# A change to a kernel

A Trainium2 kernel in Tile. Each change is traced through the code before it is run; then its result is given, and at the end why.

## The inputs

From the reference program:

~~~python
D_MODEL = 1024
BATCH = 1
SEQ = 512
DEPTH = 1
CONV_WIDTH = 512
CONV_KERNEL = 31
N_HEADS = 8
QK_NOPE_DIM = 64
QK_ROPE_DIM = 32
V_HEAD_DIM = 64
Q_LORA_RANK = 384
KV_LORA_RANK = 256
ROPE_THETA = 10000.0
Q_BLOCK = 128
QK_HEAD_DIM = QK_NOPE_DIM + QK_ROPE_DIM
MLA_WIDTH = N_HEADS * V_HEAD_DIM
D_FF = 2816
FFN_KERNEL = 3
N_BRANCHES = 2
NORM_EPS = 1e-6
IN_SPLITS = (2 * CONV_WIDTH, Q_LORA_RANK, KV_LORA_RANK, QK_ROPE_DIM, N_BRANCHES * D_MODEL)
D_IN = 2 * CONV_WIDTH + Q_LORA_RANK + KV_LORA_RANK + QK_ROPE_DIM + N_BRANCHES * D_MODEL
ATT_HEADS = 8
ATT_HEAD_DIM = 128
KV_LATENT = 256
IDX_HEADS = 8
IDX_DIM = 64
TOPK_MAX = 256
ATT_SCALE = ATT_HEAD_DIM ** -0.5
INDEX_SCALE = (IDX_HEADS ** -0.5) * (IDX_DIM ** -0.5)
DN_HEADS = 8
DN_DK = 128
DN_DV = 128
CONV_WIDTH_2 = 4
CHUNK = 64
N_GROUPS = 4
EXPERTS_PER_GROUP = 8
N_EXPERTS = N_GROUPS * EXPERTS_PER_GROUP
EXPERT_TOPK = 2
EXPERT_FF = 512
MOE_BLOCK = 128
LN_EPS = 1e-5
RMS_EPS = 1e-6
N_IN = sum(COL_SIZES)
def setup_inputs(seed=0):
    out = dict(first_inputs(seed))
    for name, value in second_inputs(seed + 1).items():
        if name != "x":
            out[name + "_2"] = value
    return out
def setup_inputs(seed=0):
    import zlib
    import numpy as np
    out = dict(_drawn_inputs(seed))
    spreads = {}
    factors = {'norm1_g': 4.662,
     'conv_dw_b': 3.056,
     'conv_ln_g': 4.217,
     'conv_ln_b': 4.872,
     'b_conv_out': 3.364,
     'q_norm_g': 8.0,
     'kv_norm_g': 8.0,
     'norm2_g': 3.224,
     'ffn_dw_b': 3.06,
     'b_ada_2': 3.941,
     'kv_norm_g_2': 8.0,
     'dn_norm_g_2': 26.552}
    for name, (base, spread) in spreads.items():
        noise = np.random.default_rng([zlib.crc32(name.encode()), seed]).standard_normal(out[name].shape)
        drawn = base * np.exp(spread * noise) if base else spread * noise
        out[name] = jnp.asarray(drawn.astype(out[name].dtype))
    for name, factor in factors.items():
        out[name] = (out[name] * factor).astype(out[name].dtype)
    return out
~~~

## The kernel

This version passes the check below. Parts that the changes do not touch are left out, as marked.

~~~python
import math
from contextlib import ExitStack
import numpy as np
import concourse.bacc as bacc
import concourse.bass as bass
import concourse.tile as tile
from concourse import mybir
from concourse.bass_utils import run_bass_kernel_spmd
from concourse.masks import make_identity
from concourse._compat import with_exitstack
F32 = mybir.dt.float32
F32R = mybir.dt.float32r
I32 = mybir.dt.int32
AF = mybir.ActivationFunctionType
ALU = mybir.AluOpType
AX = mybir.AxisListType
S = 512
D = 1024
P = 128
NT = S // P
ND = D // P
CONV_W = 512
CONV_K = 31
MLA_H = 8
D_FF = 2816
NFF = D_FF // P
EPS = 1e-6
def rope_consts():
    j = np.arange(P) % 16
    inv = (1.0 / (np.float32(10000.0) ** (np.arange(0, 32, 2, dtype=np.float32) / np.float32(32.0)))).astype(np.float32)
    b = (np.arange(P) // 16) % 8
    ph_q = np.where(b % 4 < 2, 0.25, 0.0)
    ph_k = np.array([0.25, 0.25, 0.25, -0.25, 0.5, 0.0, 0.0, 0.0])[b]
    two_pi = 2.0 * np.pi
    return np.stack([inv[j], ph_q, ph_q * two_pi, ph_k, ph_k * two_pi], axis=1).astype(np.float32)
# ... lines 36 to 38 left out
def tile_model(ctx: ExitStack, tc: tile.TileContext, A: dict, out: bass.AP, tap=None, stop=99):
    nc = tc.nc
    V, SC, PE, GP, SY = nc.vector, nc.scalar, nc.tensor, nc.gpsimd, nc.sync
    cpool = ctx.enter_context(tc.tile_pool(name="cpool", bufs=1))
    spool = ctx.enter_context(tc.tile_pool(name="spool", bufs=1))
    xpool = ctx.enter_context(tc.tile_pool(name="xpool", bufs=1))
    dense, panels = ctx.enter_context(ExitStack()), ctx.enter_context(ExitStack())
    pool = dense.enter_context(tc.tile_pool(name="pool", bufs=1, side="left"))
    wpool = panels.enter_context(tc.tile_pool(name="wpool", bufs=1, side="right"))
    psum = ctx.enter_context(tc.tile_pool(name="psum", bufs=1, space=bass.MemoryType.PSUM))
    NCH = 45
    cnt = [0]
    def nm(s):
        cnt[0] += 1
        return f"{s}_{cnt[0]}"
    def ch(s="ch"):
        return pool.tile([P, S], F32, tag="ch", name=nm(s), bufs=NCH)
    def pp(tag, s="pp"):
        return xpool.tile([P, D], F32, tag=tag, name=nm(s), bufs=4)
    def halves(t):
        return t[:, :S], t[:, S:]
    def small(n, s="sm", bufs=24, dt=F32):
        assert n <= 32
        return spool.tile([P, 32], dt, tag="small", name=nm(s), bufs=bufs)[:, :n]
    def mm(s="mm"):
        return psum.tile([P, S], F32, tag="mm", name=nm(s), bufs=4)
    def acc(s="acc"):
        return psum.tile([P, S], F32, tag="acc", name=nm(s), bufs=4)
    def r(ap):
        return ap.bitcast(F32R)
    def split(src, scale=None, tag=None):
        hi, lo = halves(pp(tag, "hl")) if tag else (ch("hi"), ch("lo"))
        split_to(hi, lo, src, scale)
        return r(hi), r(lo)
    def split_to(hi, lo, src, scale=None):
        if scale is None:
            SC.copy(r(hi), src)
            V.tensor_tensor(r(lo), src, hi, ALU.subtract)
        else:
            SC.activation(r(hi), src, AF.Copy, scale=scale)
            V.scalar_tensor_tensor(r(lo), src, scale, hi, ALU.mult, ALU.subtract)
    def wtile(tag, bufs):
        return wpool.tile([P, 1024], F32, tag=tag, name=nm(tag), bufs=bufs)
    def wraw():
        return wtile("wraw", 6)
    def wload(src, kc, n):
        v = wraw()[:, : kc * n]
        SY.dma_start(v.rearrange("p (k n) -> p k n", k=kc), src)
        return wsplit(v, kc, n)
    def wsplit(v, kc, n):
        wh = wtile("wh", 3)[:, : kc * n]
        wl = wtile("wl", 3)[:, : kc * n]
        split_to(wh, wl, v)
        f = lambda t: r(t).rearrange("p (k n) -> p k n", k=kc)
        return f(wh), f(wl)
    def mm3(ps, wh, wl, xh, xl, start, stop):
        PE.matmul(ps, lhsT=wh, rhs=xh, start=start, stop=False)
        PE.matmul(ps, lhsT=wh, rhs=xl, start=False, stop=False)
        PE.matmul(ps, lhsT=wl, rhs=xh, start=False, stop=stop)
    def proj_T(ps, w, c0, xs, cols=P):
        wh, wl = w
        n = len(xs)
        for k in range(n):
            mm3(ps, wh[:, k, c0 : c0 + cols], wl[:, k, c0 : c0 + cols], xs[k][0], xs[k][1], k == 0, k == n - 1)
    def col_T(wv, c0, xs, s="pc"):
        ps = mm(s)
        proj_T(ps, wload(wv[:, :, c0 : c0 + P], len(xs), P), 0, xs)
        return ps
    def kview(w):
        return w.rearrange("(k p) n -> p k n", p=P)
    ident = cpool.tile([P, P], F32, name="ident")
    make_identity(nc, ident)
    ones = cpool.tile([P, P], F32, name="ones")
    V.memset(ones, 1.0)
    eps_col = cpool.tile([P, 1], F32, name="eps_col")
    V.memset(eps_col, EPS)
    iota_i = spool.tile([P, 256], I32, name="iota_i")
    GP.iota(iota_i, pattern=[[1, 256]], base=0, channel_multiplier=0)
    iota = cpool.tile([P, 256], F32, name="iota")
    V.tensor_copy(iota, iota_i)
    sbase = cpool.tile([P, 32], F32, name="sbase")
    V.tensor_scalar(sbase, iota[:, :32], 64.0, None, ALU.mult)
    rc = cpool.tile([P, 5], F32, name="rc")
    SY.dma_start(rc, A["rope_consts"])
    x_sb = [xpool.tile([P, D], F32, tag="xres", name=nm("x"), bufs=4) for t in range(NT)]
# ... lines 124 to 126 left out
    def cols_group(items, name):
        stg = pool.tile([P, P], F32, tag="stg", name=nm("stg"), bufs=2)
# ... lines 129 to 137 left out
        c = cpool.tile([P, n], F32, name=f"cols_{name}")
# ... lines 139 to 141 left out
    def rows(ap):
        return ap.rearrange("o (c p) -> (o c) p", p=P)
# ... lines 144 to 148 left out
    col = cols_done
    def rstd_of(dst, src, n, eps=EPS, newton=True):
        SC.activation(dst, src, AF.Ln, scale=1.0 / n, bias=eps_col)
        SC.activation(dst, dst, AF.Exp, scale=-0.5)
        if newton:
            vh, a = ch("nvh"), ch("na")
            V.tensor_scalar(vh, src, -0.5 / n, -0.5 * eps, ALU.mult, ALU.add)
            V.tensor_tensor(a, dst, dst, ALU.mult)
            V.tensor_tensor(a, a, vh, ALU.mult)
            V.scalar_tensor_tensor(dst, a, 1.5, dst, ALU.add, ALU.mult)
    def rsqrt_col(src, scale, eps):
        v, y, a = small(1, "rsv"), small(1, "rsy"), small(1, "rsa")
        V.tensor_scalar(v, src, scale, eps, ALU.mult, ALU.add)
        V.tensor_scalar(y.bitcast(I32), v.bitcast(I32), 1, None, ALU.logical_shift_right)
        V.tensor_scalar(y.bitcast(I32), y.bitcast(I32), -1, 0x5F3759DF, ALU.mult, ALU.add)
        V.tensor_scalar(v, v, -0.5, None, ALU.mult)
        for _ in range(3):
            V.tensor_scalar(a, y, y, v, ALU.mult, ALU.mult)
            V.scalar_tensor_tensor(y, a, 1.5, y, ALU.add, ALU.mult)
        return y
    def row_rstd(xt):
        ss = small(2, "ss")
        for i in range(2):
            junk = ch("junk")
            SC.activation(junk, xt[:, i * S : (i + 1) * S], AF.Square, accum_out=ss[:, i : i + 1])
        V.tensor_tensor(ss[:, 0:1], ss[:, 0:1], ss[:, 1:2], ALU.add)
        return rsqrt_col(ss[:, 0:1], 1.0 / D, EPS)
    def rms_transpose(xt, gcol):
        diags = []
        for t in range(NT):
            rstd = row_rstd(xt[t])
            dg = pool.tile([P, P], F32, tag="diag", name=nm("diag"), bufs=6)
            V.tensor_scalar(dg, ident, rstd, None, ALU.mult)
            diags.append(dg)
        res = []
# ... lines 184 to 203 left out
    def lora(c0, n, name):
        tiles = []
        for i in range(n):
            ps = col_T(wk, c0 + i * P, h1, "lora")
            t = ch("lora")
            SC.copy(t, ps)
            tiles.append(t)
        return tiles
# ... lines 212 to 219 left out
        res = []
# ... lines 221 to 228 left out
    pos_i = pool.tile([P, S], I32, tag="ch", name=nm("pos_i"), bufs=NCH)
# ... lines 230 to 237 left out
    MAGIC = 12582912.0
    PI_LO = 3.1415925
    def trig(turn, rad):
        k = ch("trk")
        V.tensor_scalar(k, ang, float(1.0 / (2 * math.pi)), turn, ALU.mult, ALU.add)
        V.tensor_scalar(k, k, MAGIC, -MAGIC, ALU.add, ALU.add)
        t = ch("trt")
        V.scalar_tensor_tensor(t, k, -C1, ang, ALU.mult, ALU.add)
        V.scalar_tensor_tensor(t, k, -C2, t, ALU.mult, ALU.add)
        V.scalar_tensor_tensor(t, k, -C3, t, ALU.mult, ALU.add)
        V.tensor_scalar(t, t, rad, PI_LO, ALU.add, ALU.min)
        V.tensor_scalar(t, t, -PI_LO, None, ALU.max)
        SC.activation(t, t, AF.Sin)
        return t
    cs_q = trig(rc[:, 1:2], rc[:, 2:3])
    cs_k = trig(rc[:, 3:4], rc[:, 4:5])
    rawk = pool.tile([P, 256], F32, tag="rawk", name="rawk", bufs=1)
# ... lines 255 to 272 left out
    def gate_panel(i):
        ps = col_T(wk, 1696 + i * P, h1, "gates")
        if i >= 8:
            t = ch("sgate")
        else:
            if i % 2 == 0:
                gpair.extend(halves(pp("pb", "sgate")))
            t = gpair[i]
        SC.activation(t, ps, AF.Sigmoid)
        sgates.append(t)
    uc = []
    def conv_chunk(c):
        u = us[c]
        a = uu[c][1]
        SC.activation(a, u, AF.Identity, scale=dww[:, 15 * 4 + c : 15 * 4 + c + 1], bias=col["conv_dw_b"][:, c : c + 1])
        uc.append(a)
        for j in range(CONV_K):
            if j == 15:
                continue
            s = j - 15
            lo, hi = max(0, -s), S - max(0, s)
            yield lambda j=j, lo=lo, hi=hi, s=s: V.scalar_tensor_tensor(
                a[:, lo:hi], u[:, lo + s : hi + s], dww[:, j * 4 + c : j * 4 + c + 1], a[:, lo:hi], ALU.mult, ALU.add)
    def conv_gen():
        for c in range(4):
            yield from conv_chunk(c)
    cg = conv_gen()
    def conv_some(n):
        for _ in range(n):
            f = next(cg, None)
            if f is None:
                return
            f()
# ... lines 306 to 311 left out
    ATT = 96 ** -0.5
# ... lines 313 to 332 left out
    for pair in range(4):
# ... lines 334 to 349 left out
        for e in range(2):
# ... lines 351 to 363 left out
            for qt in range(NT):
# ... lines 365 to 374 left out
                dg = pool.tile([P, P], F32, tag="diag", name=nm("diag"), bufs=6)
# ... lines 376 to 427 left out
    def out_N(w, acts, K, evac, kbase=0):
        wv = kview(w)
        for half in range(2):
# ... lines 431 to 441 left out
            for t in range(NT):
                evac(t, half, accs[t])
    def add_res(t, half, ps):
        xs = x_sb[t][:, half * 512 : (half + 1) * 512]
        V.tensor_tensor(xs, xs, ps, ALU.add)
# ... lines 447 to 451 left out
    dram = ctx.enter_context(tc.tile_pool(name="dram", bufs=1, space=bass.MemoryType.DRAM))
    mod_d = dram.tile([48, P], F32, name="mod_d")
    mod_row = mod_d.rearrange("(o c) p -> o (c p)", o=1)
    def mod_gen():
        cond = cpool.tile([P, ND], F32, name="cond")
# ... lines 457 to 459 left out
        def finish():
            n, a = pend.pop(0)
            sl = slice(n * S, (n + 1) * S)
            ps = acc("mod")
            PE.matmul(ps[0:1, :], lhsT=ones[:, 0:1], rhs=a, start=True, stop=True)
            row = ch("mrow")
            SY.dma_start(row[0:1, :], A["b_ada_2"][0:1, sl])
            V.tensor_tensor(row[0:1, :], ps[0:1, :], row[0:1, :], ALU.add)
            SY.dma_start(mod_row[:, sl], row[0:1, :])
        for n in range(12):
            sl = slice(n * S, (n + 1) * S)
            a = ch("moda")
            for half in range(4):
                rv = pp("pa", "wada").rearrange("p (k n) -> p k n", k=2)
                SY.dma_start(rv, wada[:, half * 2 : half * 2 + 2, sl])
                for j in range(2):
                    k = half * 2 + j
                    if k == 0:
                        V.tensor_scalar(a, rv[:, j, :], cond[:, 0:1], None, ALU.mult)
                    else:
                        V.scalar_tensor_tensor(a, rv[:, j, :], cond[:, k : k + 1], a, ALU.mult, ALU.add)
                if half == 0 and len(pend) > 1:
                    finish()
                if half % 2:
                    yield
            pend.append((n, a))
        while pend:
            finish()
    for k in range(3):
# ... lines 489 to 494 left out
    for c in range(NFF):
        next(modg, None)
        ys = []
        for g in range(2):
# ... lines 499 to 506 left out
        V.tensor_tensor(ys[0], ys[0], ys[1], ALU.mult)
        act.append(split(ys[0], tag="pb" if c % (NFF // 2) < 4 else None))
        if len(act) == NFF // 2:
            out_N(A["w_ffn_down"][0], act, NFF // 2, add_res, kbase=c + 1 - NFF // 2)
            act = []
    for _ in modg:
        pass
    if stop <= 5:
        tap("xb", x_sb)
# ... lines 516 to 521 left out
    def brow(ap, s="brow"):
        ts = [ch(s), ch(s)]
        for i in range(2):
            SY.dma_start(ts[i], ap[:, i * S : (i + 1) * S].partition_broadcast(P))
        return ts
    gf = brow(A["norm_f_g"].rearrange("(o d) -> o d", o=1))
    for t in range(NT):
        rstd = row_rstd(x_sb[t])
        for i in range(2):
            xs = x_sb[t][:, i * S : (i + 1) * S]
            V.scalar_tensor_tensor(xs, xs, rstd, gf[i], ALU.mult, ALU.mult)
    def modulated_T(xt, scc, shc):
        for c in range(ND):
            ps = mm("tr")
            for t in range(NT):
                PE.transpose(ps[:, t * P : (t + 1) * P], xt[t][:, c * P : (c + 1) * P], ident)
            f = ch("hf")
            V.tensor_scalar(f, ps, scc[:, c : c + 1], shc[:, c : c + 1], ALU.mult, ALU.add)
            yield f
    h = [split(f) for f in modulated_T(x_sb, sc1, sh1)]
    if stop <= 6:
        tap("x2", x_sb); tap("hb2", [a[0].bitcast(F32) for a in h]); tap("hb2l", [a[1].bitcast(F32) for a in h])
        return
    w2 = kview(A["w_in_2"][0])
    rawx = wraw()[:, : ND * 88]
    rx = rawx.rearrange("p (k n) -> p k n", k=ND)
    SY.dma_start(rx[:, :, 0:72], w2[:, :, 1792:1864])
    SY.dma_start(rx[:, :, 72:88], w2[:, :, 4936:4952])
    wx = wsplit(rawx, ND, 88)
    psx = mm("px")
    proj_T(psx[:88, :], wx, 0, h, cols=88)
# ... lines 553 to 560 left out
    wabN = cpool.tile([P, NT, 24], F32, name="wabN")
    V.tensor_copy(wabN, psv)
    widx = cpool.tile([P, NT, 8], F32, name="widx")
# ... lines 564 to 570 left out
    big = cpool.tile([P, S], F32, name="big")
    GP.memset(big, 0.0)
    GP.affine_select(big, big, pattern=[[-1, S]], compare_op=ALU.is_ge, fill=-1e30, base=384, channel_multiplier=1)
    smask = [big[:, 384:512]]
    iscs = []
    for t in range(1, NT):
# ... lines 577 to 579 left out
        for hh in range(8):
            rows_ = slice((hh % 2) * 64, (hh % 2) * 64 + 64)
            ps = mm("isc")
            PE.matmul(ps[:, :nk], lhsT=qidx[hh // 2][rows_, t * P : (t + 1) * P], rhs=kidx[rows_, :nk], start=True, stop=True)
            rel = ch("rel")
            SC.activation(rel[:, :nk], ps[:, :nk], AF.Relu)
            prev = big[:, 384 - t * P : 512] if hh == 0 else isc[:, :nk]
            V.scalar_tensor_tensor(isc[:, :nk], rel[:, :nk], widx[:, t, hh : hh + 1], prev, ALU.mult, ALU.add)
    def topk_gen():
        for t in range(1, NT):
# ... lines 590 to 592 left out
            for i in range(16):
                m8 = small(8, "m8")
                src = isc if i == 0 else work
                V.max(m8, src)
                V.match_replace(work, m8, src, -3e38)
                yield
            V.tensor_tensor(work, work, isc, ALU.not_equal)
            V.tensor_scalar(work, work, -1.0, 1e30, ALU.add, ALU.mult)
# ... lines 601 to 605 left out
    def topk_some(n):
        for _ in range(n):
            if next(topk, 1) is not None:
                return
    if stop <= 7:
        for _ in topk:
            pass
        return
    def gates2(c0):
        res = []
        for i in range(8):
            ps = col_T(w2, c0 + i * P, h, "g2")
            g = ch("g2")
            SC.activation(g, ps, AF.Sigmoid)
            res.append(g)
        return res
    def branch(wname, acts, gat, add=None):
        wv = kview(A[wname][0])
        for c in range(8):
            ps = col_T(wv, c * P, acts, "br")
            V.tensor_tensor(gat[c], ps, gat[c], ALU.mult)
            if add is not None:
                V.tensor_tensor(gat[c], gat[c], add[c], ALU.add)
    y_d = dram.tile([(32 + 15) * 64, D], F32, name="y_d")
    zt = ch("zt")
    GP.memset(zt, 0.0)
    for hf in range(2):
        SY.dma_start(y_d[15 * P :, hf * S : (hf + 1) * S].rearrange("(a p) n -> p a n", p=64),
                     zt[:64, :].rearrange("p (o n) -> p o n", o=1).to_broadcast([64, 17, S]))
    def cst(n, name):
        return cpool.tile([P, n], F32, name=name)
# ... lines 637 to 663 left out
    upper = cst(P, "upper")
    GP.memset(upper, 1.0)
    GP.affine_select(upper, upper, pattern=[[1, P]], compare_op=ALU.is_ge, fill=0.0, base=0, channel_multiplier=-1)
    ub = cpool.tile([P, P], mybir.dt.bfloat16, name="ub")
    ob = cpool.tile([P, P], mybir.dt.bfloat16, name="ob")
    V.tensor_tensor(ub, upper, ident, ALU.subtract)
    V.tensor_copy(ob, ones)
    ps = mm("G")
    PE.matmul(ps[:, 0:32], lhsT=upper, rhs=gd, start=True, stop=True)
    PE.matmul(ps[:, 32:64], lhsT=ones, rhs=gd, start=True, stop=True)
    G, ktail, glast, neG = cst(32, "G"), cst(32, "ktail"), cst(32, "glast"), cst(32, "neG")
    V.tensor_copy(G, ps[:, 0:32])
# ... lines 676 to 683 left out
    capT = cst(P, "capT")
    GP.memset(capT, 0.0)
    GP.affine_select(capT, capT, pattern=[[1, P]], compare_op=ALU.is_ge, fill=-1e30, base=0, channel_multiplier=-1)
    lmask = []
    for m in (16, 32, 64):
        mk = cst(P, f"lm{m}")
        GP.memset(mk, 1.0)
        v3 = mk.rearrange("p (b e j) -> p b e j", e=2, j=m)
        if m < 64:
            GP.affine_select(v3, v3, pattern=[[-2 * m, P // (2 * m)], [0, 2], [0, m]], compare_op=ALU.is_ge, fill=0.0, base=0, channel_multiplier=1)
            GP.affine_select(v3, v3, pattern=[[2 * m, P // (2 * m)], [0, 2], [0, m]], compare_op=ALU.is_ge, fill=0.0, base=m - 1, channel_multiplier=-1)
        else:
            GP.affine_select(mk, mk, pattern=[[0, P]], compare_op=ALU.is_ge, fill=0.0, base=m - 1, channel_multiplier=-1)
        GP.memset(v3[:, :, 0, :], 0.0)
        lmask.append(mk)
    cols_group([("conv_w_2", A["conv_w_2"][0].rearrange("k (c p) -> (k c) p", p=P))], "cw2")
    cw = col["conv_w_2"]
    dng = col["dn_norm_g_2"]
    IMG = 4 * 16512
    def img(name):
        t_ = dram.tile([2 * IMG // P, P], F32, name=name)
        return t_.rearrange("a b -> (a b)")
    def img_rows(im, e):
        return bass.AP(im.tensor, im.offset + e * IMG, [[P, P], [16512, NT], [1, P]])
    def img_diag(im):
        return bass.AP(im.tensor, im.offset, [[2064, 64], [P, 16], [1, 16]])
# ... lines 710 to 714 left out
    mb = lambda mk: mk.rearrange("p (o c) -> p o c", o=1).to_broadcast([P, NT, P])
    cs = [slice(t * P, (t + 1) * P) for t in range(NT)]
    def dn_front(hh):
        tiles = []
# ... lines 719 to 729 left out
        for y, sc_ in ((k, 1.0), (q, P ** -0.5)):
            sq, rstd = ch("sq"), ch("rstd")
            SC.activation(sq, y, AF.Square)
            ps = mm("ssq")
            PE.matmul(ps, lhsT=ones, rhs=sq, start=True, stop=True)
            rstd_of(rstd, ps, 1, EPS, newton=False)
            V.scalar_tensor_tensor(y, y, sc_, rstd, ALU.mult, ALU.mult)
        ps = mm("Grow")
        for t in range(NT):
            cidx = t * 8 + hh
            PE.matmul(ps[:, cs[t]], lhsT=gd[:, cidx : cidx + 1].to_broadcast([P, P]), rhs=upper, start=True, stop=True)
        eG, dT = ch("eG"), ch("dT")
        SC.activation(eG, ps, AF.Exp)
# ... lines 743 to 748 left out
        for t in range(NT):
            PE.matmul(ps[:, cs[t]], lhsT=k[:, cs[t]], rhs=k[:, cs[t]], start=True, stop=True)
        for t in range(NT):
            cidx = t * 8 + hh
# ... lines 753 to 755 left out
        for t in range(NT):
            PE.matmul(ps[:, cs[t]], lhsT=k[:, cs[t]], rhs=q[:, cs[t]], start=True, stop=True)
        V.tensor_tensor(qk, ps, dT, ALU.mult)
        V.tensor_tensor(q, q, eG, ALU.mult)
# ... lines 760 to 771 left out
    def dn_diag(g):
# ... lines 773 to 776 left out
        SY.dma_start(b16(Dg), img_diag(bimg[i2]))
        GP.memset(X, 0.0)
        GP.memset(X[:, 0:256:17], 1.0)
        for i in range(1, 16):
            L = b16(Dg)[:, 0:i, i]
            Xv = X.rearrange("p (r c) -> p c r", r=16)[:, 0:i, 0:i]
            pv = pr[:, : i * i].rearrange("p (c j) -> p c j", c=i)
            V.tensor_tensor(pv, Xv, L.rearrange("p (o j) -> p o j", o=1).to_broadcast([64, i, i]), ALU.mult)
            V.tensor_reduce(X[:, i * 16 : i * 16 + i], pv, axis=AX.X, op=ALU.add, negate=True)
        SC.copy(b16(XT), X.rearrange("p (a b) -> p b a", a=16))
        SY.dma_start(img_diag(simg[i2]), b16(X))
        SY.dma_start(img_diag(stimg[i2]), b16(XT))
        res = []
        for e in range(2):
            St, ST = ch("S"), ch("ST")
            SY.dma_start(b4(St), img_rows(simg[i2], e))
            SY.dma_start(b4(ST), img_rows(stimg[i2], e))
            res.append((St, ST))
        return res
    def dn_levels(B, St, ST):
        for lv in range(3):
# ... lines 798 to 800 left out
            for t in range(NT):
                PE.matmul(ps[:, cs[t]], lhsT=Bm[:, cs[t]], rhs=St[:, cs[t]], start=True, stop=True)
            SC.copy(Pm, ps)
            ps2 = acc("SPT")
            for t in range(NT):
                PE.matmul(ps2[:, cs[t]], lhsT=Pm[:, cs[t]], rhs=ST[:, cs[t]], start=True, stop=True)
            if lv < 2:
                ps1 = acc("SP")
                for t in range(NT):
                    PE.matmul(ps1[:, cs[t]], lhsT=ST[:, cs[t]], rhs=Pm[:, cs[t]], start=True, stop=True)
                V.tensor_tensor(St, St, ps1, ALU.subtract)
            V.tensor_tensor(ST, ST, ps2, ALU.subtract)
            yield
    def dn_steps(hh, o, q, k, vr, kr, qk, B, ST):
        state = None
        for t in range(NT):
            cidx = t * 8 + hh
            cc = slice(cidx, cidx + 1)
            ps = acc("step")
            wk_ = ch("step")
            rr, vn = wk_[:, cs[0]], wk_[:, cs[1]]
            if t > 0:
                PE.matmul(ps[:, cs[0]], lhsT=k[:, cs[t]], rhs=state, start=True, stop=True)
                V.scalar_tensor_tensor(rr, ps[:, cs[0]], neG[:, cc], vr[:, cs[t]], ALU.mult, ALU.add)
            else:
                rr = vr[:, cs[t]]
            PE.matmul(ps[:, cs[1]], lhsT=ST[:, cs[t]], rhs=rr, start=True, stop=True)
            V.tensor_scalar(vn, ps[:, cs[1]], beta[:, cc], None, ALU.mult)
            if t < NT - 1:
                PE.matmul(ps[:, cs[2]], lhsT=kr[:, cs[t]], rhs=vn, start=True, stop=True)
                ns = wk_[:, cs[2]]
                if t == 0:
                    V.tensor_copy(ns, ps[:, cs[2]])
                else:
                    V.scalar_tensor_tensor(ns, state, glast[:, cc], ps[:, cs[2]], ALU.mult, ALU.add)
            if t > 0:
                PE.matmul(ps[:, cs[3]], lhsT=state, rhs=q[:, cs[t]], start=True, stop=False)
            PE.matmul(ps[:, cs[3]], lhsT=vn, rhs=qk[:, cs[t]], start=t == 0, stop=True)
            SC.copy(o[:, cs[t]], ps[:, cs[3]])
            state = wk_[:, cs[2]]
            yield
    def dn_out(hh, o):
        ps = col_T(w2, 4952 + hh * P, h, "z")
        z = ch("z")
        SC.activation(z, ps, AF.Silu)
        sq, rstd = ch("sq"), ch("rstd")
        SC.activation(sq, o, AF.Square)
        ps = mm("ssq")
        PE.matmul(ps, lhsT=ones, rhs=sq, start=True, stop=True)
        rstd_of(rstd, ps, P, EPS, newton=False)
        V.scalar_tensor_tensor(o, o, dng, rstd, ALU.mult, ALU.mult)
        V.tensor_tensor(o, o, z, ALU.mult)
    oD = [None] * 8
    for g in range(4):
# ... lines 855 to 861 left out
        for _ in range(3):
            for x in lv:
                next(x)
        steps = []
        for e, hh in enumerate(heads):
# ... lines 867 to 870 left out
        for _ in range(NT):
            for x in steps:
                next(x)
        for hh in heads:
            dn_out(hh, oD[hh])
# ... lines 876 to 879 left out
    merged2 = gates2(7000)
    oDs = [split(o, tag="pb" if i < 4 else None) for i, o in enumerate(oD)]
    branch("w_br_dn_2", oDs, merged2)
    ckv = []
# ... lines 884 to 890 left out
    vN = []
    for half in range(2):
        raw = wraw()
        wuvv = A["w_uv_2"][0][half * 4 : half * 4 + 4].rearrange("h (k p) d -> p k h d", p=P)
        for k in range(2):
            SY.dma_start(raw[:, k * S : (k + 1) * S].rearrange("p (h d) -> p h d", h=4), wuvv[:, k])
# ... lines 897 to 907 left out
    for hh in range(8):
# ... lines 909 to 920 left out
        for t in range(NT):
            nk = (t + 1) * P
            ps = mm("s2")
            PE.matmul(ps[:, :nk], lhsT=q[:, cs[t]], rhs=kT[:, :nk], start=True, stop=True)
            p = ch("p2")
            mx = small(1, "mx")
# ... lines 927 to 931 left out
            dg = pool.tile([P, P], F32, tag="diag", name=nm("diag"), bufs=6)
# ... lines 933 to 935 left out
        for kt in range(NT):
            ps = acc("pT2")
            for t in range(kt, NT):
                PE.matmul(ps[:, cs[t]], lhsT=ex[t][0][:, cs[kt]], rhs=ex[t][1], start=True, stop=True)
            pT = ch("pT2")
            if kt % 2 == 0:
                SC.copy(pT[:, kt * P :], ps[:, kt * P :])
            else:
                V.tensor_copy(pT[:, kt * P :], ps[:, kt * P :])
            PE.matmul(po[:, kt * P :], lhsT=vN[(hh // 4) * NT + kt][:, (hh % 4) * P : (hh % 4 + 1) * P], rhs=pT[:, kt * P :],
                      start=kt == 0, stop=kt == NT - 1)
        oA.append(split(po, tag="pa" if hh < 4 else "pb"))
    if stop <= 8:
        tap("yatt", [a[0].bitcast(F32) for a in oA]); tap("yattl", [a[1].bitcast(F32) for a in oA])
# ... lines 950 to 953 left out
    ALPHA = 2.0 ** 0.25
    NE, CAP = 32, 64
    NOV = 15
# ... lines 957 to 959 left out
    for i in range(2):
# ... lines 961 to 965 left out
        V.tensor_tensor(hg[i], hg[i], lg[i], ALU.mult)
    wr = ch("wr")[:, : ND * 36].rearrange("p (k n) -> p k n", k=ND)
    SY.dma_start(wr[:, :, 0:4], kview(A["w_route_grp_2"][0]))
    SY.dma_start(wr[:, :, 4:36], kview(A["w_route_exp_2"][0]))
    bns = [small(12, "bn", dt=F32) for _ in range(NT)]
    def add_res2(t, half, ps):
        xs = x_sb[t][:, half * S : (half + 1) * S]
        y = ch("y")
        V.tensor_tensor(y, ps, gt1[half], ALU.mult)
        V.scalar_tensor_tensor(xs, xs, ALPHA, y, ALU.mult, ALU.add)
        V.bn_stats(bns[t][:, half * 6 : half * 6 + 6], xs)
    def ln_cols(st):
        mv = small(2, "mv")
        V.bn_aggr(mv, st.rearrange("p (a b) -> p a b", a=2))
        return mv[:, 0:1], rsqrt_col(mv[:, 1:2], 1.0, 1e-5)
    def ln_apply(dst, src, mean, rstd, g, b):
        V.scalar_tensor_tensor(dst, src, mean, g, ALU.subtract, ALU.mult)
        V.scalar_tensor_tensor(dst, dst, rstd, b, ALU.mult, ALU.add)
    wo2 = kview(A["w_out_2"][0])
    accs = [acc("on") for _ in range(NT)]
    for k0 in range(0, ND, 2):
        wh, wl = wload(wo2[:, k0 : k0 + 2, 0:S], 2, S)
        for k in range(2):
            for t in range(NT):
                ah, al = (a[:, cs[t]] for a in ms[k0 + k])
                mm3(accs[t], ah, al, wh[:, k, :], wl[:, k, :], k0 + k == 0, k0 + k == ND - 1)
    for t in range(NT):
        add_res2(t, 0, accs[t])
    wo_hl = []
    for k0 in range(0, ND, 2):
        v = wraw()
        SY.dma_start(v.rearrange("p (k n) -> p k n", k=2), wo2[:, k0 : k0 + 2, S:])
# ... lines 998 to 1003 left out
    def norm_h(t):
        lnc.append(ln_cols(bns[t]))
        hrow = [ch("hrow"), ch("hrow")]
        for i in range(2):
            ln_apply(hrow[i], x_sb[t][:, i * S : (i + 1) * S], *lnc[t], hg[i], hb[i])
        hm.append(hrow)
    def logits(t):
        hT = []
        for q in range(2):
            ps = mm("hT")
            for j in range(4):
                PE.transpose(ps[:, cs[j]], hm[t][q][:, cs[j]], ident)
            f = ch("hT")
            if q == 0:
                V.tensor_copy(f, ps)
            else:
                SC.copy(f, ps)
            hT.append(f)
        for c in range(ND):
            PE.matmul(plv[:, t, :], lhsT=hT[c // 4][:, cs[c % 4]], rhs=wr[:, c, :], start=c == 0, stop=c == ND - 1)
    for t in range(NT):
        ps = acc("on")
        for k in range(ND):
            ah, al = (a[:, cs[t]] for a in ms[k])
            wh, wl = wo_hl[k // 2]
            mm3(ps, ah, al, wh[:, k % 2, :], wl[:, k % 2, :], k == 0, k == ND - 1)
        add_res2(t, 1, ps)
        norm_h(t)
# ... lines 1032 to 1034 left out
    if stop <= 11:
        for t in range(NT):
            for i in range(2):
                xs = x_sb[t][:, i * S : (i + 1) * S]
                ln_apply(xs, xs, *lnc[t], lg[i], lb[i])
        tap("x3", x_sb)
        return
    panels.close()
    ep1 = ctx.enter_context(tc.tile_pool(name="ep1", bufs=1, side="right", reuse_waits="tile"))
    N1 = 12
    def rt(n, name, dt=F32, keep=False):
        if keep:
            return cpool.tile([P, NT, n], dt, name="r_" + name)
        return ch(name).bitcast(dt)[:, : NT * n].rearrange("p (t n) -> p t n", t=NT)
    def bc(ap, n):
        return ap.to_broadcast([P, NT, n])
    lg_ = rt(36, "lgt")
    V.tensor_copy(lg_, plv)
    def argmax(src, n, oh, name):
        mx, ix = rt(1, name + "m"), rt(1, name + "i")
        io = iota.rearrange("p (o n) -> p o n", o=1)[:, :, :n].to_broadcast([P, NT, n])
        V.tensor_reduce(mx, src, axis=AX.X, op=ALU.max)
        V.tensor_tensor(oh, src, bc(mx, n), ALU.is_lt)
        V.scalar_tensor_tensor(oh, oh, 64.0, io, ALU.mult, ALU.add)
        V.tensor_reduce(ix, oh, axis=AX.X, op=ALU.min)
        V.tensor_tensor(oh, io, bc(ix, n), ALU.is_equal)
        return mx
# ... lines 1062 to 1065 left out
    V.tensor_scalar(pen, goh, -1.0, 3e38, ALU.add, ALU.mult)
    m32 = rt(NE, "m32")
    for t in range(NT):
        V.tensor_tensor(m32[:, t, :].rearrange("p (g e) -> p g e", g=4), lg_[:, t, 4:36].rearrange("p (g e) -> p g e", g=4),
                        pen[:, t, :].rearrange("p (g o) -> p g o", o=1).to_broadcast([P, 4, 8]), ALU.add)
    E = [rt(NE, "E0"), rt(NE, "E1")]
    m1 = argmax(m32, NE, E[0], "a")
    V.scalar_tensor_tensor(m32, E[0], -3.4e38, m32, ALU.mult, ALU.add)
    m2 = argmax(m32, NE, E[1], "b")
    Mb = cpool.tile([P, NT, NE], mybir.dt.bfloat16, name="Mb")
    V.tensor_tensor(Mb, E[0], E[1], ALU.add)
    ps = mm("rank")
    rk = ps[:, : NT * NE].rearrange("p (t n) -> p t n", t=NT)
    pc = ps[:, NT * NE : (NT + 1) * NE]
    for t in range(NT):
        PE.matmul(pc, lhsT=ob, rhs=Mb[:, t, :], start=t == 0, stop=t == NT - 1)
    for t in range(NT):
        for t2 in range(t + 1):
            PE.matmul(rk[:, t, :], lhsT=ub if t2 == t else ob, rhs=Mb[:, t2, :], start=t2 == 0, stop=t2 == t)
    ge, gs, e2 = rt(4, "ge"), rt(1, "gs"), rt(1, "e2")
    gate1, gate2 = rt(1, "gate1", keep=True), rt(1, "gate2", keep=True)
    V.tensor_tensor(ge, gl, bc(gm, 4), ALU.subtract)
    SC.activation(ge, ge, AF.Exp)
    V.tensor_tensor(e2, m2, m1, ALU.subtract)
    SC.activation(e2, e2, AF.Exp)
    nbi = ch("nbi").bitcast(I32)[:, :NE]
    nb = ch("nb")[:, :NE]
    V.tensor_scalar(nb, pc, -1.0, 0.0, ALU.add, ALU.max)
    V.tensor_copy(nbi, nb)
    V.tensor_scalar(nbi, nbi, 6, None, ALU.arith_shift_right)
    V.tensor_copy(nb, nbi)
    oend = [nb, ch("oe0")[:, :NE], ch("oe1")[:, :NE]]
    cur = 0
    for i, sft in enumerate((1, 2, 4, 8, 16)):
        nxt = 1 + i % 2
        V.tensor_copy(oend[nxt][:, :sft], oend[cur][:, :sft])
        V.tensor_tensor(oend[nxt][:, sft:], oend[cur][:, sft:], oend[cur][:, : NE - sft], ALU.add)
        cur = nxt
    oe = oend[cur]
    obase = ch("obase")[:, :NE]
    V.tensor_tensor(obase, oe, nb, ALU.subtract)
    V.tensor_scalar(obase, obase, float(CAP), float(NE * CAP - CAP), ALU.mult, ALU.add)
    V.tensor_tensor(obase, obase, sbase, ALU.subtract)
    rankf, rowt = rt(NE, "rankf"), rt(NE, "rowt")
    V.tensor_copy(rankf, rk)
    b3 = lambda x: x.rearrange("p (o n) -> p o n", o=1).to_broadcast([P, NT, NE])
    V.tensor_scalar(rowt, rankf, float(CAP), None, ALU.is_ge)
    V.tensor_tensor(rowt, rowt, b3(obase), ALU.mult)
    V.tensor_tensor(rowt, rowt, rankf, ALU.add)
    V.tensor_tensor(rowt, rowt, b3(sbase), ALU.add)
    rowf = cpool.tile([P, 2, NT], F32, name="rowf")
    rows_i = cpool.tile([P, 2, NT], I32, name="rows_i")
    rj = rt(NE, "rj")
    for j in range(2):
        V.tensor_tensor(rj, rowt, E[j], ALU.mult)
        V.tensor_reduce(rowf[:, j, :], rj, axis=AX.X, op=ALU.add)
    V.tensor_copy(rows_i, rowf)
    V.tensor_reduce(gs, ge, axis=AX.X, op=ALU.add)
# ... lines 1124 to 1128 left out
    ovi = cpool.tile([1, 16], I32, name="ovi")
    ovf = cpool.tile([1, 16], F32, name="ovf")
    ovc = ch("ovc")[0:1, : NOV * NE].rearrange("p (b e) -> p b e", b=NOV)
    V.tensor_tensor(ovc, oe[0:1, :].rearrange("p (o e) -> p o e", o=1).to_broadcast([1, NOV, NE]),
                    iota[0:1, :NOV].rearrange("p (b o) -> p b o", o=1).to_broadcast([1, NOV, NE]), ALU.is_le)
    V.tensor_reduce(ovf[:, 0:NOV], ovc, axis=AX.X, op=ALU.add)
    V.tensor_scalar(ovf[:, 0:NOV], ovf[:, 0:NOV], float(NE - 1), None, ALU.min)
    V.tensor_copy(ovf[:, 15:16], oe[0:1, NE - 1 : NE])
    V.tensor_copy(ovi, ovf)
    hN = []
    for t in range(NT):
        hh_, hl_ = pp("pa", "hNh"), pp("pb", "hNl")
        for i in range(2):
            split_to(hh_[:, i * S : (i + 1) * S], hl_[:, i * S : (i + 1) * S], hm[t][i])
        hN.append((r(hh_), r(hl_)))
    for t in range(NT):
        for i in range(2):
            xs = x_sb[t][:, i * S : (i + 1) * S]
            ln_apply(xs, xs, *lnc[t], lg[i], lb[i])
            if stop > 12:
                V.tensor_scalar(xs, xs, ALPHA, None, ALU.mult)
    if stop <= 12:
        tap("lg", [lg_.rearrange("p a b -> p (a b)")]); tap("gate", [gate1.rearrange("p a b -> p (a b)"), gate2.rearrange("p a b -> p (a b)")])
        tap("rows", [rows_i[:, j, :] for j in range(2)]); tap("ovi", [ovi])
        return
    dense.close()
    ep2 = ctx.enter_context(tc.tile_pool(name="ep2", bufs=1, side="left", reuse_waits="tile"))
    N2 = 2
    nraw = [0]
    def eraw(loop=False):
        i = nraw[0] % (N1 + N2)
        if loop:
            i = N1
        else:
            nraw[0] += 1
        if i < N1:
            return ep1.tile([P, D], F32, tag="eraw", name=nm("eraw"), bufs=N1)
        return ep2.tile([P, D], F32, tag="eraw2", name=nm("eraw"), bufs=N2)
    gt2 = ep2.tile([P, D], F32, name="gt2")
    SY.dma_start(gt2, mod_row[:, 5 * D : 6 * D].partition_broadcast(P))
    V.tensor_scalar(gt2, gt2, 1.0, None, ALU.add)
    def onehot(rel, n, weights=None):
        oh = ep2.tile([P, NT * 256], F32, tag="oh", name=nm("oh"), bufs=1)
        ov = oh[:, : NT * n].rearrange("p (t n) -> p t n", t=NT)
        for t in range(NT):
            o1 = ep2.tile([P, 256], F32, tag="oh1", name=nm("oh1"), bufs=2)[:, :n]
            if weights is None:
                V.tensor_scalar(o1, iota[:, :n], rel[:, t : t + 1], None, ALU.is_equal)
                V.scalar_tensor_tensor(r(ov[:, t, :]), iota[:, :n], rel[:, NT + t : NT + t + 1], o1, ALU.is_equal, ALU.add)
            else:
                V.tensor_scalar(o1, iota[:, :n], rel[:, t : t + 1], weights[0][:, t, :], ALU.is_equal, ALU.mult)
                V.tensor_scalar(ov[:, t, :], iota[:, :n], rel[:, NT + t : NT + t + 1], weights[1][:, t, :], ALU.is_equal, ALU.mult)
                V.tensor_tensor(ov[:, t, :], ov[:, t, :], o1, ALU.add)
        return ov
    def gather(rel, ne):
        n = ne * CAP
        ov = onehot(rel, n)
        xs = ep2.tile([P, ND * 512], F32, tag="xs", name=nm("xs"), bufs=2)
        xv = xs[:, : ND * 2 * n].rearrange("p (c e s j) -> p c e s j", c=ND, e=ne, s=2)
        for c in range(ND):
            ps = mm("xg")
            for s_ in range(2):
                for t in range(NT):
                    PE.matmul(ps[:, s_ * n : (s_ + 1) * n], lhsT=hN[t][s_][:, c * P : (c + 1) * P], rhs=r(ov[:, t, :]),
                              start=t == 0, stop=t == NT - 1)
            pv = ps[:, : 2 * n].rearrange("p (s e j) -> p e s j", s=2, e=ne)
            if c % 2 == 0:
                SC.copy(r(xv[:, c]), pv)
            else:
                V.tensor_copy(r(xv[:, c]), pv)
        return r(xs[:, : ND * 2 * n]).rearrange("p (c e n) -> p c e n", c=ND, e=ne)
    def ew(src, n, q, loop=False):
        raw = eraw(loop)
        SY.dma_start(raw.rearrange("p (k n) -> p k n", k=n), src.rearrange("(k p) n -> p k n", p=P)[:, q * n : (q + 1) * n, :])
        return raw
    def gate_up(wg, wu, xs, res, raws=(), loop=False):
        acts = []
        for m, w in ((0, wg), (1, wu)):
            ps = mm("gu")
            for q in range(4):
                raw = raws[4 * m + q] if raws else ew(w, 2, q, loop)
                wh = ep2.tile([P, D], F32, tag="ewh", name=nm("ewh"), bufs=3)
                wl = ep2.tile([P, D], F32, tag="ewl", name=nm("ewl"), bufs=3)
                split_to(wh, wl, raw)
                for k in range(2):
                    lh = xs[:, 2 * q + k, :]
                    PE.matmul(ps, lhsT=lh, rhs=r(wh)[:, k * 512 : (k + 1) * 512], start=q == 0 and k == 0, stop=False)
                    PE.matmul(ps, lhsT=lh, rhs=r(wl)[:, k * 512 : (k + 1) * 512], start=False, stop=q == 3 and k == 1)
                if q < 3:
                    yield
            tmp = ep2.tile([P, 512], F32, tag="eh", name=nm("et"), bufs=6)
            g = ep2.tile([P, 512], F32, tag="eh", name=nm("eg"), bufs=6)
            SC.copy(tmp[:CAP, :], ps[CAP:, :])
            V.tensor_tensor(g[:CAP, :], ps[:CAP, :], tmp[:CAP, :], ALU.add)
            if m == 0:
                SC.activation(g[:CAP, :], g[:CAP, :], AF.Silu)
            acts.append(g)
            if m == 0:
                yield
        g, u = acts
        V.tensor_tensor(g[:CAP, :], g[:CAP, :], u[:CAP, :], ALU.mult)
        ps = mm("hT")
        for c in range(4):
            PE.transpose(ps[:, c * CAP : (c + 1) * CAP], g[:CAP, c * P : (c + 1) * P], ident[:CAP, :CAP])
        hT = ep2.tile([P, 4 * CAP], F32, tag="ehT", name=nm("ehT"), bufs=2)
        V.tensor_copy(hT, ps[:, : 4 * CAP])
        res.append(hT)
    def down(wd, hT, y, raws=(), loop=False):
        pys = [acc("py"), acc("py")]
        for c in range(4):
            raw = raws[c] if raws else ew(wd, 1, c, loop)
            for half in range(2):
                PE.matmul(pys[half][:CAP, :], lhsT=hT[:, c * CAP : (c + 1) * CAP], rhs=raw[:, half * 512 : (half + 1) * 512], start=c == 0, stop=c == 3)
                yield
        for half in range(2):
            hs = slice(half * S, (half + 1) * S)
            V.tensor_tensor(y[:, hs], pys[half][:CAP, :], gt2[:CAP, hs], ALU.mult)
    def run(*gens):
        gens = [g for g in gens if g is not None]
        while gens:
            gens = [g for g in gens if next(g, 1) is None]
    wg, wu, wd = A["w_gate_2"][0], A["w_up_2"][0], A["w_down_2"][0]
    rflat = rowf.rearrange("p j t -> p (j t)")
    def rel_cols(base):
        rel = small(8, "rel")
        V.tensor_scalar(rel, rflat, -float(base), None, ALU.add)
        return rel
    def ytile():
        return ep2.tile([P, D], F32, tag="ey", name=nm("ey"), bufs=2)
    relv = cpool.tile([P, 8], F32, name="relv")
    V.tensor_scalar(relv, rflat, -float(NE * CAP), None, ALU.add)
    raws0 = [ew(w, 2, q) for w in (wg[0], wu[0]) for q in range(4)]
    n_ov = nc.values_load(ovi[0:1, 15:16], min_val=0, max_val=NOV)
    with tc.For_i(0, n_ov, 1) as ib:
        ei = nc.values_load(ovi[0:1, bass.ds(ib, 1)], engines=(mybir.EngineType.SP,), min_val=0, max_val=NE - 1)
        dyn = lambda w: w[bass.ds(ei, 1)].rearrange("o k n -> (o k) n")
        xo = gather(relv, 1)
        hT = []
        run(gate_up(dyn(wg), dyn(wu), xo[:, :, 0, :], hT, loop=True))
        yo = ytile()
        run(down(dyn(wd), hT[0], yo[:CAP, :], loop=True))
        SY.dma_start(y_d[bass.ds(ib * CAP + NE * CAP, CAP), :], yo[:CAP, :])
        V.tensor_scalar(relv, relv, -float(CAP), None, ALU.add)
    xg = gather(rel_cols(0), 4)
    prev = None
    for e in range(NE):
        if e % 2 == 0:
            y = ytile()
        if e and e % 4 == 0:
            xg = xn
        hT = []
        gens = [gate_up(wg[e], wu[e], xg[:, :, e % 4, :], hT, raws0 if e == 0 else ())]
        if prev is not None:
            gens.append(down(*prev[1:]))
        run(*gens)
        if prev is not None and prev[0] % 2 and prev[0] < NE - 1:
            GP.dma_start(y_d[(prev[0] - 1) * CAP : (prev[0] + 1) * CAP, :], py)
        py = y
        prev = (e, wd[e], hT[0], y[e % 2 * CAP : (e % 2 + 1) * CAP, :])
        if e % 4 == 2 and e < NE - 4:
            xn = gather(rel_cols((e // 4 + 1) * 4 * CAP), 4)
    rawsd = [ew(wd[NE - 1], 1, c) for c in range(4)]
    lg2, lb2 = eraw(), eraw()
    SY.dma_start(lg2, A["ln_g_2"][0, 1:2, :].partition_broadcast(P))
    SY.dma_start(lb2, A["ln_b_2"][0, 1:2, :].partition_broadcast(P))
    ov = onehot(rel_cols(NE * CAP - P), P, (gate1, gate2))
    ps = mm("ohT")
    for t in range(NT):
        PE.transpose(ps[:, cs[t]], ov[:, t, :], ident)
    ohT = ep2.tile([P, 512], F32, tag="eh", name="ohT", bufs=6)
    V.tensor_copy(ohT, ps)
    pre = []
    for t in range(NT):
        ya, yb = eraw(), eraw()
        for j, dst in ((0, ya), (1, yb)):
            GP.indirect_dma_start(out=dst, out_offset=None, in_=y_d, in_offset=bass.IndirectOffsetOnAxis(ap=rows_i[:, j, t : t + 1], axis=0))
        V.scalar_tensor_tensor(ya, ya, gate1[:, t, :], x_sb[t], ALU.mult, ALU.add)
        V.scalar_tensor_tensor(ya, yb, gate2[:, t, :], ya, ALU.mult, ALU.add)
        pre.append(ya)
    run(down(*prev[1:], raws=rawsd))
    for t in range(NT):
        st = small(12, "bn")
        pf = []
        for half in range(2):
            hs = slice(half * S, (half + 1) * S)
            ps = acc("fin") if t % 2 else mm("fin")
            PE.matmul(ps, lhsT=ident, rhs=pre[t][:, hs], start=True, stop=False)
            PE.matmul(ps, lhsT=ohT[:, cs[t]], rhs=y[:, hs], start=False, stop=True)
            V.bn_stats(st[:, half * 6 : half * 6 + 6], ps)
            pf.append(ps)
        mean, rstd = ln_cols(st)
        for half in range(2):
            hs = slice(half * S, (half + 1) * S)
            ln_apply(pre[t][:, hs], pf[half], mean, rstd, lg2[:, hs], lb2[:, hs])
            SY.dma_start(out[0, t * P : (t + 1) * P, hs], pre[t][:, hs])
def kernel(**inputs):
    arrs = {k: np.asarray(v) for k, v in inputs.items()}
    arrs["rope_consts"] = rope_consts()
    nc = bacc.Bacc("TRN2", target_bir_lowering=False, num_devices=1)
    A = {}
    for name, a in arrs.items():
        A[name] = nc.dram_tensor(f"in_{name}_dram", a.shape, mybir.dt.from_np(a.dtype), kind="ExternalInput").ap()
    out = nc.dram_tensor("out_0_dram", (1, S, D), F32, kind="ExternalOutput").ap()
    with tile.TileContext(nc) as tc:
        tile_model(tc, A, out)
    r = run_bass_kernel_spmd(nc, [{f"in_{k}_dram": v for k, v in arrs.items()}], core_ids=[0])
    return r.results[0]["out_0_dram"]
~~~

## The check

Each version is built for the chip and then run in the instruction-level simulator with its race detector on. The run must end, and the outputs must be finite and agree with the reference within bounds. A version can fail by a data race, a semaphore race, a deadlock, NaN or inf, wrong values, a read of memory that it has not written, or a refusal by the build. The simulator fills memory that was never written with NaN and refuses most reads of bytes that still belong to an earlier tile. Tile gives a tile its slot at its first write; tiles of one tag take their slots in the order in which the code first writes them, while other ready work may be reordered; a deadlock over slots is found when the kernel is built.

## Change 1, to the kernel above

~~~diff
--- before.py
+++ after.py
@@ -1180,11 +1180,12 @@
                 V.tensor_scalar(ov[:, t, :], iota[:, :n], rel[:, NT + t : NT + t + 1], weights[1][:, t, :], ALU.is_equal, ALU.mult)
                 V.tensor_tensor(ov[:, t, :], ov[:, t, :], o1, ALU.add)
         return ov
-    def gather(rel, ne):
+    def gather(rel, ne, res):
         n = ne * CAP
         ov = onehot(rel, n)
         xs = ep2.tile([P, ND * 512], F32, tag="xs", name=nm("xs"), bufs=2)
         xv = xs[:, : ND * 2 * n].rearrange("p (c e s j) -> p c e s j", c=ND, e=ne, s=2)
+        res.append(r(xs[:, : ND * 2 * n]).rearrange("p (c e n) -> p c e n", c=ND, e=ne))
         for c in range(ND):
             ps = mm("xg")
             for s_ in range(2):
@@ -1196,7 +1197,7 @@
                 SC.copy(r(xv[:, c]), pv)
             else:
                 V.tensor_copy(r(xv[:, c]), pv)
-        return r(xs[:, : ND * 2 * n]).rearrange("p (c e n) -> p c e n", c=ND, e=ne)
+            yield
     def ew(src, n, q, loop=False):
         raw = eraw(loop)
         SY.dma_start(raw.rearrange("p (k n) -> p k n", k=n), src.rearrange("(k p) n -> p k n", p=P)[:, q * n : (q + 1) * n, :])
@@ -1211,7 +1212,7 @@
                 wl = ep2.tile([P, D], F32, tag="ewl", name=nm("ewl"), bufs=3)
                 split_to(wh, wl, raw)
                 for k in range(2):
-                    lh = xs[:, 2 * q + k, :]
+                    lh = xs[0][:, 2 * q + k, xs[1], :]
                     PE.matmul(ps, lhsT=lh, rhs=r(wh)[:, k * 512 : (k + 1) * 512], start=q == 0 and k == 0, stop=False)
                     PE.matmul(ps, lhsT=lh, rhs=r(wl)[:, k * 512 : (k + 1) * 512], start=False, stop=q == 3 and k == 1)
                 if q < 3:
@@ -1227,26 +1228,27 @@
                 yield
         g, u = acts
         V.tensor_tensor(g[:CAP, :], g[:CAP, :], u[:CAP, :], ALU.mult)
+        res.append(g)
+        yield
+    def down(wd, g, y, raws=(), loop=False):
         ps = mm("hT")
         for c in range(4):
             PE.transpose(ps[:, c * CAP : (c + 1) * CAP], g[:CAP, c * P : (c + 1) * P], ident[:CAP, :CAP])
         hT = ep2.tile([P, 4 * CAP], F32, tag="ehT", name=nm("ehT"), bufs=2)
         V.tensor_copy(hT, ps[:, : 4 * CAP])
-        res.append(hT)
-    def down(wd, hT, y, raws=(), loop=False):
+        yield
         pys = [acc("py"), acc("py")]
         for c in range(4):
             raw = raws[c] if raws else ew(wd, 1, c, loop)
             for half in range(2):
                 PE.matmul(pys[half][:CAP, :], lhsT=hT[:, c * CAP : (c + 1) * CAP], rhs=raw[:, half * 512 : (half + 1) * 512], start=c == 0, stop=c == 3)
+                if c == 3:
+                    hs = slice(half * S, (half + 1) * S)
+                    V.tensor_tensor(y[:, hs], pys[half][:CAP, :], gt2[:CAP, hs], ALU.mult)
                 yield
-        for half in range(2):
-            hs = slice(half * S, (half + 1) * S)
-            V.tensor_tensor(y[:, hs], pys[half][:CAP, :], gt2[:CAP, hs], ALU.mult)
-    def run(*gens):
-        gens = [g for g in gens if g is not None]
-        while gens:
-            gens = [g for g in gens if next(g, 1) is None]
+    def run(g):
+        for _ in g:
+            pass
     wg, wu, wd = A["w_gate_2"][0], A["w_up_2"][0], A["w_down_2"][0]
     rflat = rowf.rearrange("p j t -> p (j t)")
     def rel_cols(base):
@@ -1262,31 +1264,44 @@
     with tc.For_i(0, n_ov, 1) as ib:
         ei = nc.values_load(ovi[0:1, bass.ds(ib, 1)], engines=(mybir.EngineType.SP,), min_val=0, max_val=NE - 1)
         dyn = lambda w: w[bass.ds(ei, 1)].rearrange("o k n -> (o k) n")
-        xo = gather(relv, 1)
-        hT = []
-        run(gate_up(dyn(wg), dyn(wu), xo[:, :, 0, :], hT, loop=True))
+        xo, go = [], []
+        run(gather(relv, 1, xo))
+        run(gate_up(dyn(wg), dyn(wu), (xo[0], 0), go, loop=True))
         yo = ytile()
-        run(down(dyn(wd), hT[0], yo[:CAP, :], loop=True))
+        run(down(dyn(wd), go[0], yo[:CAP, :], loop=True))
         SY.dma_start(y_d[bass.ds(ib * CAP + NE * CAP, CAP), :], yo[:CAP, :])
         V.tensor_scalar(relv, relv, -float(CAP), None, ALU.add)
-    xg = gather(rel_cols(0), 4)
-    prev = None
+    xg, gx = [], []
+    gx.append(gather(rel_cols(0), 4, xg))
+    downs, done = [], []
     for e in range(NE):
         if e % 2 == 0:
             y = ytile()
-        if e and e % 4 == 0:
-            xg = xn
-        hT = []
-        gens = [gate_up(wg[e], wu[e], xg[:, :, e % 4, :], hT, raws0 if e == 0 else ())]
-        if prev is not None:
-            gens.append(down(*prev[1:]))
-        run(*gens)
-        if prev is not None and prev[0] % 2 and prev[0] < NE - 1:
-            GP.dma_start(y_d[(prev[0] - 1) * CAP : (prev[0] + 1) * CAP, :], py)
-        py = y
-        prev = (e, wd[e], hT[0], y[e % 2 * CAP : (e % 2 + 1) * CAP, :])
-        if e % 4 == 2 and e < NE - 4:
-            xn = gather(rel_cols((e // 4 + 1) * 4 * CAP), 4)
+        if e % 4 == 0 and e < NE - 4:
+            gx.append(gather(rel_cols((e // 4 + 1) * 4 * CAP), 4, xg))
+        g = []
+        if e == 0:
+            next(gx[0])
+            next(gx[0])
+        gu = gate_up(wg[e], wu[e], (xg[e // 4], e % 4), g, raws0 if e == 0 else ())
+        for i in range(8):
+            next(gu)
+            if i == 2 and e:
+                downs.append(down(wd[e - 1], gp, yp))
+            downs = [d for d in downs if next(d, 1) is None]
+            if i == 2 and e > 1 and e % 2 == 0:
+                GP.dma_start(y_d[(e - 2) * CAP : e * CAP, :], yd)
+            n = e % 4 * 8 + i
+            if e == 0 and i < 3:
+                next(gx[0])
+                next(gx[0])
+            elif e < NE - 4 and n % 3 == 0:
+                next(gx[-1], None)
+        gp, yp = g[0], y[e % 2 * CAP : (e % 2 + 1) * CAP, :]
+        if e % 2:
+            yd = y
+    for d in downs:
+        run(d)
     rawsd = [ew(wd[NE - 1], 1, c) for c in range(4)]
     lg2, lb2 = eraw(), eraw()
     SY.dma_start(lg2, A["ln_g_2"][0, 1:2, :].partition_broadcast(P))
@@ -1305,7 +1320,7 @@
         V.scalar_tensor_tensor(ya, ya, gate1[:, t, :], x_sb[t], ALU.mult, ALU.add)
         V.scalar_tensor_tensor(ya, yb, gate2[:, t, :], ya, ALU.mult, ALU.add)
         pre.append(ya)
-    run(down(*prev[1:], raws=rawsd))
+    run(down(wd[NE - 1], gp, yp, rawsd))
     for t in range(NT):
         st = small(12, "bn")
         pf = []
~~~

### Trace

1. The diff, hunk by hunk.
- `gather` becomes a generator: it appends the `xs` view to `res` before the `c` loop and yields after each chunk `c`. Tags `xs` (bufs=2), `oh` (bufs=1), `mm` (bufs=4).
- `gate_up` reads `xs[0][:, 2*q+k, xs[1], :]`. It now ends at the product `g`, appends it and yields once more. Tag `eh` (bufs=6).
- `down` takes over the transposes (`mm("hT")`, `ehT`), yields, then evacuates each half into `y` at `c == 3`. Tags `acc`, `ey`, `eraw`.
- `run` drains one generator.
- The `For_i` body uses the new signatures.
- The expert loop is rescheduled: 8 steps per expert, `down` starts at `i == 2`, the `y_d` store is at `i == 2`, and gathers are interleaved.
- The last `down` is called with `rawsd`.

2. Does `gate_up` have 8 yields? For m=0 there are three (`q < 3`) plus one (`if m == 0`). For m=1 there are three plus the new final one. That makes 8, so no `next(gu)` raises. `res.append(g)` runs before the eighth yield, so `g[0]` exists after the loop.

3. Is `xg[e // 4]` present and written before it is read?
- e=0: both gathers are created but not started. Two `next(gx[0])` append `xg[0]` and write c=0,1. Step i reads chunks 2q and 2q+1 with q=i for i<4. After i=0, 1, 2 the pairs c=2,3, c=4,5 and c=6,7 are written, each one step before its read. That is 8 calls for 8 yields.
- `gx[1]` is advanced when `n % 3 == 0`: n=3, 6 (e=0), 9, 12, 15 (e=1), 18, 21 (e=2), 24 (e=3, i=0) write c=0..7. `xg[1]` is appended at n=3, after `xg[0]`, so the order of the list holds.
- e=4: n=0, 3, ..., 21 are eight calls, done by e=6.
- The last gather is created at e=24 and finished at e=26. It gives `xg[7]` for e=28..31.
Every chunk is written ahead of its reader. The shape is `[P, 128]` per (c, e), the same as the old slice.

4. When does `down(e-1)` write `y`? It has 1 + 8 = 9 yields and is appended at expert e, i=2.
- (e, i=2): call 1, the transposes and `hT`.
- (e, i=3..7): calls 2..6, which are c0h0, c0h1, c1h0, c1h1, c2h0.
- (e+1, i=0): c2h1.
- (e+1, i=1): c3h0 and the write of `y[:, 0:512]`.
- (e+1, i=2): c3h1 and the write of `y[:, 512:1024]`.
- (e+1, i=3): exhausted and dropped.

5. Which writes precede the store at e=2, i=2? The line is `GP.dma_start(y_d[(e - 2) * CAP : e * CAP, :], yd)`, with rows 0..128. `yd` was set at the end of e=1 and is the tile of experts 0 and 1, all 128 partitions.
- `down(0)` starts at (1, 2) and finishes its ninth call at (2, 2), just before the DMA. Partitions 0..63 are fully written.
- `down(1)` is appended at (2, 2) and makes only call 1 there. Its writes to `yp = y[64:128, :]` come at (3, 1) and (3, 2).
The DMA is therefore traced while partitions 64..127 of `yd` have no writer. Tile orders accesses by the traced history, so the later writes become write-after-read against the DMA. They wait for it, and the DMA does not wait for them. In the passing code the store came after `run(*gens)` had drained `down` of the odd expert. That ordering is gone.

6. What do those bytes hold? `ey` has bufs=2.
- If the overflow loop is present, `yo` is a tile of the same tag and only `yo[:CAP]` is written.
- For the first `y`, partitions 64..127 either were never written or belong to a tile of the closed `dense` pool, whose side `ep2` reuses.
- From e=6 at the latest they hold an earlier `ey` tile's odd half.
In each case the DMA reads bytes that this tile has not written. The simulator refuses most reads of bytes that belong to an earlier tile. The same fault repeats at every even e from 2 to 30.

7. Does a slot deadlock stop the build before that?
- `acc`: `down(e-1)` first writes its `pys` at (e, 3) and (e, 4) and releases them at (e+1, 1) and (e+1, 2). The next pair starts at (e+1, 3). At most 2 of 4 are live.
- `mm`: the `gu` tile is live across up to 4 steps. `hT` and `xg` tiles are written and read inside one step. Worst case for m=1: gu at i=4, gathers at two of the steps 4..6, release at i=7. That is at most two other allocations in between, under 4. For e=0, m=0: gu at i=0, then six gather tiles before its release at i=3. With strict rotation this would be a cycle, but slots come from a free pool, and each gather tile is released by its own copy, so 3 slots keep turning over.
- `oh` (bufs=1): `gx[0]` makes its last read at (0, 2) and `gx[1]` first writes at (0, 3). Later gathers are likewise sequential.
- `xs` (bufs=2): `xg[2]` is first written at (4, 0), after the last read of `xg[0]` at (3, 7).
- `eh` (bufs=6): `g` is held until (e+1, 2). The next expert's `tmp` and `g` come at i=3, so at most 4 are live.
- `ey` (bufs=2): the y of experts 0,1 is last written at (3, 2). The y of experts 2,3 is first written at (4, 1), and the y of 4,5 at (6, 1), after the first is released.
- `ehT` (bufs=2): at (e+1, 2) the old `hT` has its last read and the new one is written, which is two tiles.
- `eraw`: a `down` raw lives at most two steps, against 12 + 2 slots. `raws0` holds 8 during e=0, as before.
No cycle appears.

8. The remaining places.
- After e=31, `downs` holds `down(30)` with three calls left, and `for d in downs: run(d)` finishes it.
- `down(31)` runs last, and `y[:, hs]` is read only afterwards, so the final tile is complete.
- The accumulation flags are unchanged. Each `pys` half and each `gu` tile has its own bank, and a gather chunk's two groups run one after the other inside one step.
- The `For_i` body runs the three generators in sequence with the same instructions.
- Operands and engines are unchanged, and no space is added.

9. Weighing. The build is expected to succeed by step 7. The fault of step 5 follows from trace order and is certain on every schedule: the first store at e=2 reads 64 partitions of `yd` one expert too early. It is expected to be reported as a read of unwritten or foreign bytes. NaN is the second possibility, and a slot deadlock is a distant third.

Verdict before the run: it reads memory that it has not written, or goes out of bounds (chance of passing: 2 in 100).

### Result

The version read memory that it had not written, or went out of bounds.

~~~text
RuntimeError: Attempt to read data for sbuf tensor ey_2581_12556 (id: 1995) accessed memory that's potentially conflicting with
  - diag_2247_10903 (line 932, id: 1716)
  - diag_2252_10914 (line 932, id: 1720)
  - diag_2274_10997 (line 932, id: 1734)
  - diag_2279_11008 (line 932, id: 1738)
  - diag_2284_11019 (line 932, id: 1742)
  - diag_2289_11030 (line 932, 
~~~

## Trying a fix

Step 5 found this: `ey_2581` is the `yd` tile stored too early, and the `diag` tiles of line 932 are its slot's former owners, as step 6 foresaw; the message is cut there. The repair must place each store after both experts' `down`, which ends one expert later.

~~~diff
--- before.py
+++ after.py
@@ -1290,6 +1290,6 @@
                 downs.append(down(wd[e - 1], gp, yp))
             downs = [d for d in downs if next(d, 1) is None]
-            if i == 2 and e > 1 and e % 2 == 0:
-                GP.dma_start(y_d[(e - 2) * CAP : e * CAP, :], yd)
+            if i == 2 and e > 2 and e % 2:
+                GP.dma_start(y_d[(e - 3) * CAP : (e - 1) * CAP, :], yd)
             n = e % 4 * 8 + i
             if e == 0 and i < 3:
~~~

At e=3, i=2 the ninth call of `down(1)` has just filled the last half of `yd`, which changes only after step 7. Odd e from 3 to 31 store experts 0 to 29, as before the change. The `ey` slot is needed again only at (6, 1), so two buffers suffice. The remaining risk is a hidden slot deadlock: at e=0 six gather tiles of `mm` turn over while `gu` holds its bank. Chance of passing: 88 in 100.

The patched version passed the check.

The run confirms the build, the slots, `mm` at e=0 included, and the values; the patched version was not run on a chip. The patch cures the fault: the store now reads `yd` after both halves have writers. It adds no order beyond that and keeps the new schedule, giving up only the early issue, since each store comes one expert later. The printed code shows no second place to mend.

## Why change 1 failed

The deciding rule comes from the language's tracking of accesses and from the check: a read traced before its writer does not wait for it, and most reads of bytes of an earlier tile are refused. Before the change, `run(*gens)` drained the odd expert's `down` before the store. The code settles that a chip would be harmed too (not run): `y_d` would hold stale rows for odd experts 1..29, which `indirect_dma_start` gathers into the output.

The trace in hindsight. The forecast was right. Steps 4 and 5 decided it. Step 7 has one false count: "gathers at two of the steps 4..6" is wrong, because `n % 3 == 0` holds at only one of three consecutive steps, so at most one gather tile is allocated there; this changed nothing. The result settles step 6's doubt: the bytes belonged to tiles of the closed pool. It also shows that the build found no slot deadlock, as step 7 held, and the patched version's pass bears that out.

To carry over. When producers become generators stepped by a hand-made schedule, count each one's yields to find the step of its last write, and check that every store of a shared tile is traced after the last write of every part that the store reads.
